# A change to a kernel

A Trainium2 kernel in raw Bass. Each change is traced through the code before it is run; then its result is given, and at the end why.

## The inputs

From the reference program:

~~~python
D_MODEL = 1024
BATCH = 1
SEQ = 256
DEPTH = 1
PLE_DIM = 256
EPS = 1e-6
RET_HEADS = 4
RET_DK = 128
RET_DV = 128
RET_CHUNK = 128
SWA_HEADS = 8
SWA_KV_HEADS = 2
SWA_GROUP = SWA_HEADS // SWA_KV_HEADS
SWA_HD = 64
WINDOW = 128
N_GROUPS = 4
EXPERTS_PER_GROUP = 8
N_EXPERTS = N_GROUPS * EXPERTS_PER_GROUP
EXPERT_FF = 256
TOP_K = 2
RET_QK = RET_HEADS * RET_DK
RET_V = RET_HEADS * RET_DV
SWA_Q = SWA_HEADS * SWA_HD
SWA_KV = SWA_KV_HEADS * SWA_HD
IN_SPLITS = (RET_QK, RET_QK, RET_V, RET_V, SWA_Q, SWA_KV, SWA_KV, D_MODEL, D_MODEL)
IN_WIDTH = sum(IN_SPLITS)
DEPTH_2 = 2
CTX_LEN = 256
GRID_W = 64
N_BRANCHES = 3
NA_HEADS = 8
NA_HEAD_DIM = 64
NA_WIDTH = NA_HEADS * NA_HEAD_DIM
NA_WIN_H = 8
NA_WIN_W = 16
GM_GROUPS = 4
GM_CHUNK = 128
GM_GROUP_DIM = 128
GM_WIDTH = GM_GROUPS * GM_GROUP_DIM
MLA_HEADS = 8
MLA_Q_RANK = 256
MLA_KV_RANK = 128
MLA_NOPE = 64
MLA_ROPE = 32
MLA_V = 64
MLA_QK = MLA_NOPE + MLA_ROPE
ROPE_AXIS_PAIRS = MLA_ROPE // 4
ROPE_THETA = 10000.0
def setup_inputs(seed=0):
    out = dict(first_inputs(seed))
    for name, value in second_inputs(seed + 1).items():
        if name != "x":
            out[name + "_2"] = value
    return out
def setup_inputs(seed=0):
    import zlib
    import numpy as np
    out = dict(_drawn_inputs(seed))
    spreads = {}
    factors = {'ret_gn_g': 3.67,
     'q_norm_g': 4.237,
     'k_norm_g': 4.325,
     'b_router_group': 3.081,
     'b_router_expert': 2.678,
     'ple_gate_norm_g': 8.0,
     'ple_norm_g': 6.32,
     'ctx_2': 3.168,
     'g_norm1_2': 8.0,
     'g_norm2_2': 5.313,
     'na_q_gain_2': 8.0,
     'na_k_gain_2': 8.0,
     'na_rpb_2': 43.308,
     'gm_ln_g_2': 8.0,
     'gm_ln_b_2': 8.0,
     'gm_b_s_2': 8.0,
     'mla_cq_gain_2': 8.0,
     'mla_ckv_gain_2': 8.0,
     'mla_w_uq_2': 2.936,
     'mla_q_gain_2': 8.0,
     'mla_k_gain_2': 8.0,
     'attn_sinks': 8.0}
    for name, (base, spread) in spreads.items():
        noise = np.random.default_rng([zlib.crc32(name.encode()), seed]).standard_normal(out[name].shape)
        drawn = base * np.exp(spread * noise) if base else spread * noise
        out[name] = jnp.asarray(drawn.astype(out[name].dtype))
    for name, factor in factors.items():
        out[name] = (out[name] * factor).astype(out[name].dtype)
    return out
~~~

## The kernel

This version passes the check below. Parts that the changes do not touch are left out, as marked.

~~~python
from contextlib import ExitStack
import numpy as np
import concourse.bass as bass
from concourse import mybir
F32 = mybir.dt.float32
F32R = mybir.dt.float32r
ALU = mybir.AluOpType
ACT = mybir.ActivationFunctionType
AX = mybir.AxisListType
P = 128
D = 1024
KD = D // P
S = 256
ST = S // P
EPS = 1e-6
NEG = -1e30
RET_H, RET_D = 4, 128
SWA_H, SWA_D, SWA_KV = 8, 64, 2
N_GROUPS, PER_GROUP, FF = 4, 8, 256
# ... lines 20 to 24 left out
MLA_H, MLA_QK, MLA_NOPE, MLA_ROPE, MLA_V = 8, 96, 64, 32, 64
FFN = 4 * D
HEADS = [h + kind * MLA_H for h in range(MLA_H) for kind in range(2)]
C1 = dict(rq=0, rk=512, rv=1024, rg=1536, sq=2048, sk=2560, sv=2688, gates=2816)
# ... lines 29 to 40 left out
N_VEC = _n
LC_G, LC_B, LC_WS, LC_BS, N_LC = 0, 512, 1024, 1536, 2048
RING = 3
SLOT = 2048
CHUNK = 1024
BUFS = 3
FIRST = 2
# ... lines 48 to 50 left out
ACC = 4
# ... lines 52 to 56 left out
LANES = P // LANE
ROUNDS = 12
TWO = (3, 5, 7, 9, 11)
# ... lines 60 to 64 left out
def experts_of(r):
    if r == 0:
        return list(range(LANES))
    first = LANES + 3 * (r - 1) - sum(x < r for x in TWO)
# ... lines 69 to 73 left out
class Plan:
    def __init__(self):
        self.blocks = []
        self.block_at = {}
        self.block_end = {}
        self.tiles = []
        self.tile_at = {}
        self.freed = {}
        self.read = {"act": 0, "dve": 0}
        self.chunks = []
        self.chunk_end = []
        self.chunk_tile = []
        self.parts = 0
        self.floor = 0
        self.floors = []
        self.banks = tuple(range(ACC))
        self.turn = 0
        self.bank_at = {}
        self.before = []
        self.last_on = {}
    def rotate(self, banks):
        self.banks = banks
        self.turn = len(self.tiles)
    def block(self, name, source, kt, cols):
        self.block_at[name] = len(self.blocks)
# ... lines 99 to 105 stand in the diff
        self.tile_at[name] = at
        self.tiles.append((name, reader))
        self.read[reader] += 1
        self.freed[name] = (reader, self.read[reader])
        if block is not None:
            self.block_end[block] = ("tile", len(self.tiles))
# ... lines 112 to 117 left out
    def fm(self, names, source, reader, behind=None):
        for i in range(0, len(names), 2):
            n = min(2, len(names) - i)
            name = "w_" + names[i]
            self.block(name, source[:, i * P:(i + n) * P], KD, n * P)
            for j in range(n):
                self.tile(names[i + j], reader)
                self.chunk(name, 0, KD, j * P, P, ("tile", len(self.tiles)), len(self.tiles))
                for extra in (behind or {}).get(i + j, []):
                    self.tile(*extra)
    def fm_half(self, names, source, reader):
        name = "w_" + names[0]
        self.block(name, source, KD // 2, 4 * P)
        for c in range(2):
            for j in range(2):
                self.tile(names[2 * c + j], reader)
            self.chunk(name, 0, KD // 2, c * 2 * P, 2 * P, ("tile", len(self.tiles)), len(self.tiles))
# ... lines 135 to 142 left out
        for hf in range(2):
# ... lines 144 to 149 left out
            end = ("part", self.parts) if q < 3 else ("tile", len(self.tiles))
# ... lines 151 to 153 left out
    def finish(self):
        need, last, land = [], 0, []
        for b, (name, *_) in enumerate(self.blocks):
            if b >= RING:
                kind, count = self.block_end[self.blocks[b - RING][0]]
                if kind == "tile":
                    last = max(last, count)
            land.append(last)
        last = 0
        for i, (b, *_) in enumerate(self.chunks):
            last = max(last, land[b], self.floors[i])
            if i >= BUFS:
                last = max(last, self.chunk_tile[i - BUFS])
            need.append(last)
# ... lines 168 to 179 stand in the diff
    first, n = {"q": (0, 4), "cq": (4, 2), "u": (6, 4 if l == 0 else 2)}[name]
    return {j: [(f"B{l}norm{first + j}", "act")] for j in range(n)}
def make_plan(t):
    plan = Plan()
    plan.tile("n_mix", "act")
    w = t["w_in"]
    at = lambda name, n=512: w[:, C1[name]:C1[name] + n]
    plan.fm(four("sq"), at("sq"), "act")
    plan.fm(["sk0", "sk1"], t["w_sk"], "act")
    plan.tm("sv", at("sv", P), ST, P, "act")
    plan.fm(four("rq"), at("rq"), "act", {j: [(f"hn1_{j}", "act")] for j in range(3)})
    plan.fm(four("rk")[0:2], at("rk")[:, 0:2 * P], "act")
# ... lines 192 to 209 stand in the diff
    plan.tile("router", "act")
    plan.chunk("w_router", 0, KD, 0, 36, ("tile", len(plan.tiles)), len(plan.tiles))
    plan.tile("logits", "dve")
    plan.n_before_moe = len(plan.blocks)
# ... lines 214 to 217 left out
        L = f"B{l}"
        tok = 2 * S if l == 0 else S
        w = t["w_in_2"][l]
        at = lambda name, n=512: w[:, C2[name]:C2[name] + n]
# ... lines 222 to 259 left out
def program(nc, t, out):
    plan = make_plan(t)
    ctx = ExitStack()
    with ctx:
# ... lines 264 to 270 left out
        def sem(name):
            return ctx.enter_context(nc.semaphore(name))
        X = sb("X", [P, KD, 2 * S])
# ... lines 274 to 276 left out
        A, AR = views("A", [P, 16384], "AR", [P, 16384])
        BR = sb("BR", [P, 4096])
        SQ = sb("SQ", [P, 2, 512])
        SCR, CR = views("SCR", [P, BUFS * 2 * CHUNK], "CR", [P, BUFS, 2, CHUNK])
        R = sb("R", [P, 2, 512])
        TMP = sb("TMP", [P, 2, 512])
        CST = sb("CST", [P, 3, P])
        VEC = sb("VEC", [P, N_VEC])
        LC = sb("LC", [P, N_LC])
        ROPE = sb("ROPE", [P, 2 * S + 2 * P])
        MOD = sb("MOD", [P, 2, 48, 2])
# ... lines 288 to 294 left out
        EPS_COL = VEC[:, 0:1]
# ... lines 296 to 302 left out
        NS = cut(4096, KD, 512)
        NS2 = cut(0, KD, 512)
        RQ, RK, RV, RG = cut(0, 4, S), cut(1024, 4, S), cut(2048, ST, 512), cut(3072, 4, S)
        QK, SV, YR, YS = cut(4096, 6, S), cut(5632, ST, P), cut(5888, 4, S), cut(6912, 4, S)
        RSM = cut(7936, 2, 384)
        BRET = BR[:, 0:1536].rearrange("p (h n) -> p h n", h=RET_H)
        BSWA = BR[:, 1536:3584].rearrange("p (h n) -> p h n", h=SWA_H)
        XS = cut(0, 2, KD * P).rearrange("p g (d n) -> p g d n", d=KD)
        YHI, YLO = AR[:, 2048:3072], AR[:, 3072:4096]
# ... lines 312 to 334 left out
        RX, at = {}, 0
# ... lines 336 to 354 left out
        loaded_in = sem("loaded_in")
        landed = [sem(f"weights_landed{i}") for i in range(RING)]
        loaded_x = sem("loaded_x")
        part_used, hi_done, lo_done = sem("part_used"), sem("chunk_high_done"), sem("chunk_split")
        norm_hi = sem("norm_high_done")
        summed = sem("squares_summed")
        tile_ready = sem("tile_ready")
        freed = {"act": sem("tile_freed_by_act"), "dve": sem("tile_freed_by_dve")}
        phase = {e: sem(f"phase_{e}") for e in ("pe", "act", "dve")}
# ... lines 364 to 370 stand in the diff
        scores_ready, negmax, exp_done, probs = (sem("scores_ready"), sem("negmax_ready"), sem("exp_done"),
                                                 sem("probs_ready"))
        pt_ready, pt_copied, o_ready, o_stored = (sem("pt_ready"), sem("pt_copied"), sem("o_ready"),
                                                  sem("o_stored"))
        branch_hi, branch_split = sem("branch_high"), sem("branch_split")
        merged, merged_hi, merged_split = sem("merged"), sem("merged_high"), sem("merged_split")
# ... lines 377 to 411 left out
        def lens(l):
            T = 2 * S if l == 0 else S
            return dict(
# ... lines 415 to 419 left out
                Y=BR[:, 0:KD * T].rearrange("p (k n) -> p k n", k=KD))
        KRB, KRF, KRG, KRM = PS[:, 4, :], PS[:, 5, :], A[:, 10240:10752], A[:, 10752:11264]
        def part(at, n, T):
# ... lines 423 to 428 left out
        def merged_parts(k, T):
            lo = 4096 if T == S else (8192 if k < 4 else 12288 - 4 * T)
            hi = 8192 if T == S else 4096
            return AR[:, hi + k * T:hi + k * T + T], AR[:, lo + k * T:lo + k * T + T]
# ... lines 433 to 447 left out
        def lane_weights(n, at):
            W, O = pair_lanes(n // 2), over_pair(n // 2)[:, n % 2 * CHUNK + at:n % 2 * CHUNK + at + 512]
# ... lines 450 to 474 left out
        def bank_of(name):
            return PS[:, plan.bank_at[name], :]
# ... lines 477 to 490 left out
        BANDS = ["rk2", "rk3", "rv", "rg0", "rg1", "rg2", "rg3"]
# ... lines 492 to 607 left out
        def _(gp):
# ... lines 609 to 633 left out
            gp.wait_ge(merged_split, KD)
# ... lines 635 to 641 left out
            for st in range(2):
                gp.dma_start(SCM[st], t["c_rows"][:, st * D:st * D + D]).then_inc(c_between, 16)
            gp.wait_ge(tile_ready, plan.tile_at["B0mix3"] + 1)
            for n in range(MOD_EARLY, MOD_TILES):
                load_mod(0, n)
            gp.wait_ge(tile_ready, plan.tile_at["B0out7"] + 1)
            gp.dma_start(BR[:, 2 * D:4 * D], t["c_rows"]).then_inc(c_again, 16)
# ... lines 649 to 653 left out
            gp.dma_start(BR[:, :], t["na_bias"][1]).then_inc(bias1_loaded, 16)
        @block.tensor
# ... lines 656 to 662 stand in the diff
                pe.drain().then_inc(phase["pe"], 1)
                for e in ("act", "dve"):
                    pe.wait_ge(phase[e], ph[0])
            def end_phase():
                ph[0] += 1
                pe.drain().then_inc(phase["pe"], 1)
            def open_tile(name):
                before = plan.before[plan.tile_at[name]]
                if before is not None:
                    reader, count = plan.freed[plan.tiles[before][0]]
                    pe.wait_ge(freed[reader], count)
                return bank_of(name)
            def weights(name):
                n = plan.block_at[name]
                _, _, kt, cols = plan.blocks[n]
                pe.wait_ge(landed[n % RING], 16 * (n // RING + 1))
                return ring[:, n % RING, 0:kt * cols].rearrange("p (k n) -> p k n", k=kt)
            def fm(W, tile, c0, M, rhs, kt, T):
                bank = open_tile(tile)
                for k in range(kt):
                    mm = pe.matmul(bank[0:M, 0:T], W[:, k, c0:c0 + M], rhs(k), start=(k == 0), stop=(k == kt - 1))
                mm.then_inc(tile_ready, 1)
            def split_weights():
                i = c["chunk"]
                c["chunk"] += 1
                pe.wait_ge(lo_done, i + 1)
                return chunk_views(i)[1:]
            def product(bank, w, x, k, start, stop, skip=False):
                (wh, wl), (xh, xl) = w, x
                pe.matmul(bank, wh, xh, start=start, stop=False, skip_group_check=skip)
                pe.matmul(bank, wh, xl, start=False, stop=False, skip_group_check=skip)
                return pe.matmul(bank, wl, xh, start=False, stop=stop, skip_group_check=skip)
            def fm3(tile, T, x=None):
# ... lines 696 to 703 stand in the diff
            def fm3_first(tiles, T):
                banks = [open_tile(tile) for tile in tiles]
                W = [split_weights() for _ in tiles]
                for k in range(KD):
                    pe.wait_ge(normed, waits.pop(0))
                    for bank, w in zip(banks, W):
                        mm = product(bank[:, 0:T], [part[:, k, :] for part in w], (HH[:, k, 0:T], HL[:, k, 0:T]),
                                     k, k == 0, k == KD - 1)
                        if k == KD - 1:
                            mm.then_inc(tile_ready, 1)
            opened = []
            def context_half(tile):
                bank, W = open_tile(tile), split_weights()
# ... lines 717 to 721 left out
            def other_half(tiles):
                for k in range(KD):
                    pe.wait_ge(normed, waits.pop(0))
# ... lines 725 to 729 left out
            def tm3(name, n, cols):
                banks = [open_tile(f"{name}{j}") for j in range(n)]
                for q in range(4):
                    W = split_weights()
# ... lines 734 to 743 left out
            def tm3_small(name, n, cols, bias=None):
                W = split_weights()
# ... lines 746 to 783 left out
            def attention_steps(units, L):
# ... lines 785 to 788 left out
                def scores(p):
# ... lines 790 to 797 left out
                    for u in us:
                        bank, bias = score_bank(u0 + u, L), units[u]["bias"]
# ... lines 800 to 802 left out
                def turn(p):
# ... lines 804 to 816 left out
                def values(p):
                    bank = value_bank(p0 + p, L)
                    pe.wait_ge(pt_copied, u0 + 2 * p + 2)
                    if L == "A" and p:
                        pe.wait_ge(o_stored, p0 + p)
                    elif p0 + p >= 2:
                        pe.wait_ge(o_stored, p0 + p - 1)
# ... lines 824 to 831 left out
            def attention(units, L):
                scores, turn, values = attention_steps(units, L)
# ... lines 834 to 836 left out
                for p in range(n_pairs):
                    turn(p)
                    if p + 2 < n_pairs:
                        scores(p + 2)
# ... lines 841 to 851 stand in the diff
                            if j % 2 == 0:
                                W = split_weights()
                            at = slice((j % 2) * P, (j % 2) * P + P)
                            for k in range(4):
                                if hf == 0 and j == 0:
                                    c["branch"] += 1
                                    pe.wait_ge(branch_split, c["branch"])
# ... lines 859 to 870 stand in the diff
            h_ready(1)
            fm3_first([f"sq{j}" for j in range(FIRST)], S)
            for j in range(FIRST, 4):
                fm3(f"sq{j}", S)
            for j in range(SWA_KV):
                fm3(f"sk{j}", S)
            tm3_small("sv", ST, P)
            for j in range(4):
                fm3(f"rq{j}", S)
                if j < 3:
                    head_sums([f"hn1_{j}"])
            for j in range(2):
                fm3(f"rk{j}", S)
            band_scores, band_turn, band_values = attention_steps(swa_units(), "A")
# ... lines 885 to 890 stand in the diff
                if name == "rv":
                    tm3("rv", ST, 512)
                else:
# ... lines 894 to 932 stand in the diff
            def embed(v):
# ... lines 934 to 954 left out
            W = split_weights()
# ... lines 956 to 1182 left out
        def _(act):
            ph = [0]
            c = dict(step=0, squares=0, rstd=0, hn=0, hnr=0, ml=0, unit=0, gate=0, x=0, chunk=0, scaled=0, merged=0)
            def next_phase():
                ph[0] += 1
                act.drain().then_inc(phase["act"], 1)
                for e in ("pe", "dve"):
                    act.wait_ge(phase[e], ph[0])
# ... lines 1191 to 1194 left out
            def split(name, most=10 ** 6):
                while c["chunk"] < min(plan.split_by[plan.tile_at[name]], most):
                    i = c["chunk"]
                    c["chunk"] += 1
                    b = plan.chunks[i][0]
                    act.wait_ge(landed[b % RING], 16 * (b // RING + 1))
                    if i >= BUFS:
                        kind, count = plan.chunk_end[i - BUFS]
                        act.wait_ge(tile_ready if kind == "tile" else part_used, count)
                    src, hi, _ = chunk_views(i)
                    act.activation(hi, src, ACT.Copy).then_inc(hi_done, 1)
            def bank(name):
# ... lines 1207 to 1214 stand in the diff
            def ln_exp():
                act.preload_act_table_set("natural_log_exp_and_others")
            def norm_square(k, src, sq, x_tiles=None):
                if x_tiles:
                    split(x_tiles(k))
# ... lines 1220 to 1230 stand in the diff
                        behind[k]()
                    for st in range(T // S):
                        at = slice(st * S, st * S + S)
                        c["scaled"] += 1
                        act.wait_ge(scaled, c["scaled"])
                        if shift is None:
                            act.activation(HH[:, k, at], where[:, k, at], ACT.Copy).then_inc(norm_hi, 1)
                        else:
                            act.activation(HH[:, k, at], where[:, k, at], ACT.Identity, bias=shift(st, k)
                                           ).then_inc(norm_hi, 1)
            def evacuate(name, dst, func=ACT.Copy, M=P, T=512):
                act.activation(dst, bank(name)[0:M, 0:T], func).then_inc(freed["act"], 1)
# ... lines 1243 to 1284 left out
            def merge(L, ys, Y, T):
                n = len(ys)
                def merged_high(k):
                    c["merged"] += 1
                    act.wait_ge(merged, c["merged"])
                    act.activation(merged_parts(k, T)[0], Y[:, k, 0:T], ACT.Copy).then_inc(merged_hi, 1)
                for b in range(n):
                    for hf in range(2):
                        if L == "B0" and b == 0 and hf:
# ... lines 1294 to 1299 stand in the diff
                                if L == "A" and b == 0:
                                    act.wait_ge(ret_done, j + 1)
                                act.activation(branch_parts(b, T)[0][:, j, :], ys[b][:, j, 0:T], ACT.Copy
                                               ).then_inc(branch_hi, 1)
                            if b or hf:
# ... lines 1305 to 1315 stand in the diff
            for j in range(4):
                evacuate(f"sq{j}", QK[:, j, :], T=S)
                if 1 <= j <= ST:
                    if j == 1:
                        act.wait_ge(loaded_c, 16)
                    act.activation(SC[:, j - 1, :], SC[:, j - 1, :], ACT.Silu).then_inc(silu_c, 1)
# ... lines 1322 to 1326 left out
            act.wait_ge(freed["act"], plan.freed[f"sk{SWA_KV - 1}"][1])
            qk = QK.rearrange("p j n -> p (j n)")
            for j in range(4):
                if j < 3:
                    act.activation(SQ[:, j % 2, :], qk[:, j * 512:j * 512 + 512], ACT.Square).then_inc(hn_sq, 1)
                evacuate(f"rq{j}", RQ[:, j, :], T=S)
                if j < 3:
                    if j == 2:
                        act.wait_ge(hn_done, 1)
                    inverse_root(f"hn1_{j}", R[:, 1 - j % 2, :], 1.0 / 64, 512).then_inc(hn_rstd, 1)
            c["hn"] = 3
# ... lines 1338 to 1343 stand in the diff
                if name == "rv":
                    for j in range(ST):
                        evacuate(f"rv{j}", RV[:, j, :])
                else:
                    evacuate(name, (RK if name[1] == "k" else RG)[:, int(name[2]), :], T=S)
                for u in (2 * p + 2, 2 * p + 3):
                    band_expo(u)
                if p:
# ... lines 1352 to 1377 stand in the diff
            norm_high(S, where=NS2, behind={2: lambda: copy_ple(0), 4: lambda: copy_ple(1)})
            act.activation(LT, bank("router")[0:36, 0:S], ACT.Identity, bias=SM[0:36, 256:257]).then_inc(freed["act"], 1)
            act.wait_ge(freed["act"], plan.freed["router"][1])
            act.nop().then_inc(logits_copied, 1)
# ... lines 1382 to 1388 left out
            act.activation(RX["gexp"], RX["gsub"], ACT.Exp).then_inc(router_exp, 1)
# ... lines 1390 to 1392 left out
            act.activation(RX["ratio"], RX["dist"], ACT.Exp).then_inc(router_exp, 1)
# ... lines 1394 to 1473 left out
            for l in range(2):
# ... lines 1475 to 1522 left out
                def square(n):
                    i = HEADS[n]
                    Ti = T if i < MLA_H else 512
                    M = MLA_QK if i < MLA_H else MLA_NOPE
# ... lines 1527 to 1529 left out
                    act.activation(SQ[0:M, n % 2, 0:Ti], bank(f"{L}raw{i}")[0:M, 0:Ti], ACT.Square).then_inc(ml_sq, 1)
                square(0)
                for n, i in enumerate(HEADS):
# ... lines 1533 to 1537 left out
                    inverse_root(f"{L}ss{i}", R[:, n % 2, 0:Ti], 1.0 / MLA_QK, Ti).then_inc(ml_rstd, 1)
# ... lines 1539 to 1541 left out
                next_phase()
                attention(mla_units(l), L, True)
                next_phase()
                merge(L, [b["YN"], b["U"], b["YM"]], b["Y"], T)
# ... lines 1546 to 1553 stand in the diff
                def up(g):
                    for j in range(GT):
# ... lines 1556 to 1562 left out
                        act.wait_ge(freed["act"], plan.freed[name][1])
# ... lines 1564 to 1575 left out
        def _(dve):
# ... lines 1577 to 1579 left out
            def next_phase():
                ph[0] += 1
                dve.drain().then_inc(phase["dve"], 1)
                for e in ("pe", "act"):
                    dve.wait_ge(phase[e], ph[0])
# ... lines 1585 to 1588 left out
            def split(name, most=10 ** 6):
                while c["chunk"] < min(plan.split_by[plan.tile_at[name]], most):
                    c["chunk"] += 1
                    dve.wait_ge(hi_done, c["chunk"])
                    src, hi, lo = chunk_views(c["chunk"] - 1)
                    dve.tensor_tensor(lo, src, hi, ALU.subtract).then_inc(lo_done, 1)
            def bank(name):
                split(name)
                dve.wait_ge(tile_ready, plan.tile_at[name] + 1)
                return bank_of(name)
# ... lines 1599 to 1611 left out
            def norm(n, src, dst, T, gain, r=0):
                wait_rstd()
                for k in range(n):
                    dve.scalar_tensor_tensor(out=dst(k), in0=src(k), scalar=gain(k), in1=R[:, r, 0:T],
                                             op0=ALU.mult, op1=ALU.mult).then_inc(normed, 1)
                c["normed"] += n
# ... lines 1618 to 1641 left out
            def norm_modulated(T, n, l, shift_tile, where=NS):
                norm_split(T, lambda st, k: MA[:, n, st, k:k + 1],
                           lambda st, k: MOD[:, l, shift_tile + k, st:st + 1], where)
# ... lines 1645 to 1683 left out
            def merge(L, ys, Y, T):
                n = len(ys)
                def merged_rest(k):
                    c["merged_hi"] += 1
                    dve.wait_ge(merged_hi, c["merged_hi"])
                    hi, lo = merged_parts(k, T)
                    dve.tensor_tensor(lo, Y[:, k, 0:T], hi, ALU.subtract).then_inc(merged_split, 1)
                for b in range(n):
                    for j in range(4):
# ... lines 1693 to 1697 left out
                                          ).then_inc(branch_split, 1)
                        if L == "B0" and b:
# ... lines 1700 to 1714 stand in the diff
                            dve.tensor_tensor(dst, SG[:, j, 0:T], ps, ALU.mult).then_inc(freed["dve"], 1)
                            own(name)
                            if b:
                                ins = dve.tensor_tensor(y, y, TMP[:, j % 2, 0:T], ALU.add)
                                if b == n - 1:
# ... lines 1720 to 1733 stand in the diff
                    return x.rearrange("p (t o) -> p t o", o=1).broadcast_to([P, ST, n])
                def priority(n):
                    return VEC[:, at + 8 - n:at + 8].rearrange("p (o e) -> p o e", o=1).broadcast_to([P, ST, n])
# ... lines 1737 to 1739 left out
                dve.tensor_copy(RX["logits"], bank("logits")[:, 0:36 * ST]).then_inc(freed["dve"], 1)
# ... lines 1741 to 1756 left out
                first, second = tiles("first", PER_GROUP), tiles("second", PER_GROUP)
# ... lines 1758 to 1838 left out
            def modulate_next(l):
                if c["mod"][l] == len(steps[l]):
                    return
                n, st = steps[l][c["mod"][l]]
# ... lines 1843 to 1860 left out
            def modulation_bias(l, n0, n1):
                b0 = VEC_AT["bmod"][0] + MOD_TILES * l
                for st in range(2):
                    last = n1 if l == 0 or st == 0 else min(n1, 2 * KD)
# ... lines 1865 to 1873 left out
            for j, name in enumerate(four("sq") + ["sk0", "sk1", "sv0", "sv1"]):
                split(name)
                if 2 <= j:
                    modulate_next(0)
            qk = QK.rearrange("p j n -> p (j n)")
            for i in range(3):
                split(f"hn1_{i}")
                dve.wait_ge(hn_rstd, i + 1)
                x = qk[:, i * 512:i * 512 + 512]
# ... lines 1883 to 1929 stand in the diff
                                              op0=ALU.mult, op1=ALU.mult))
                dve.scalar_tensor_tensor(out=YR[:, hd, :], in0=YR[:, hd, :], scalar=vec("ret_b", hd),
                                         in1=RG[:, hd, :], op0=ALU.add, op1=ALU.mult).then_inc(ret_done, 1)
            YA = BR[:, 0:KD * S].rearrange("p (k n) -> p k n", k=KD)
            merge("A", [YR, YS], YA, S)
            for j in range(KD):
# ... lines 1936 to 1939 left out
                dve.tensor_tensor(X[:, j, 0:S], X[:, j, 0:S], bank(name)[:, 0:S], ALU.add).then_inc(freed["dve"], 1)
                own(name)
                c["x"] += 1
                dve.nop().then_inc(x_ready, 1)
# ... lines 1944 to 2038 left out
            for l in range(2):
# ... lines 2040 to 2119 left out
                def scale(n):
# ... lines 2121 to 2159 left out
                for j in range(KD):
                    split(f"{L}out{j}")
# ... lines 2162 to 2169 stand in the diff
                        dve.wait_ge(hid_sq, hid0 + g * GT + j + 1)
                        dve.wait_ge(hid_hi, hid0 + g * GT + j + 1)
                        hi, lo = hidden(g, j, T)
                        dve.tensor_tensor(lo, SQ[:, j % 2, 0:T], hi, ALU.subtract).then_inc(hid_ready, 1)
                    for j in range(GT):
                        name = f"{L}up{g * GT + j}"
                        split(name)
                        dve.wait_ge(freed["act"], plan.freed[name][1])
# ... lines 2178 to 2180 left out
                        dve.tensor_tensor(SQ[:, j % 2, 0:T], relu, relu, ALU.mult).then_inc(hid_sq, 1)
# ... lines 2182 to 2292 left out
        w_in=i["w_in"][0],
# ... lines 2294 to 2315 left out
~~~

## The check

Each version is built for the chip and then run in the instruction-level simulator with its race detector on. The run must end, and the outputs must be finite and agree with the reference within bounds. A version can fail by a data race, a semaphore race, a deadlock, NaN or inf, wrong values, a read of memory that it has not written, or a refusal by the build. The simulator fills memory that was never written with NaN and refuses most reads of bytes that still belong to an earlier tile.

## Change 1, to the kernel above

~~~diff
--- before.py
+++ after.py
@@ -99,7 +99,7 @@
         self.blocks.append((name, source, kt, cols))
     def tile(self, name, reader, block=None):
         at = len(self.tiles)
-        bank = self.banks[(at - self.turn) % len(self.banks)] if len(self.banks) < ACC else at % ACC
+        bank = self.banks[(at - self.turn) % len(self.banks)]
         self.bank_at[name] = bank
         self.before.append(self.last_on.get(bank))
         self.last_on[bank] = at
@@ -168,12 +168,20 @@
         self.split_by = [sum(n <= t for n in need) for t in range(len(self.tiles))]
 def four(name, j0=0):
     return [f"{name}{j0 + j}" for j in range(4)]
-def merge_blocks(plan, L, w_in, gates, w_o, T):
+def merge_blocks(plan, L, w_in, gates, w_o, T, behind=None):
     for b, w in enumerate(w_o):
         for hf in range(2):
             c = gates + b * D + hf * 512
-            plan.fm(four(f"{L}gate{b}{hf}"), w_in[:, c:c + 512], "act")
-            plan.fm_half(four(f"{L}o{b}{hf}"), w[:, hf * 512:hf * 512 + 512], "dve")
+            last = b == len(w_o) - 1 and hf == 1
+            if last:
+                plan.rotate(tuple(range(2 * ACC)))
+                plan.fm_half(four(f"{L}o{b}{hf}"), w[:, hf * 512:hf * 512 + 512], "dve")
+            plan.fm(four(f"{L}gate{b}{hf}"), w_in[:, c:c + 512], "act", behind if b == hf == 0 else None)
+            if b == hf == 0:
+                plan.rotate(tuple(range(ACC)))
+            if not last:
+                plan.fm_half(four(f"{L}o{b}{hf}"), w[:, hf * 512:hf * 512 + 512], "dve")
+    plan.rotate(tuple(range(ACC)))
 def out_blocks(plan, L, w):
     plan.fm([f"{L}out{j}" for j in range(KD)], w, "dve")
 def norms_behind(l, name):
@@ -192,18 +200,10 @@
     plan.rotate((0, 1))
     plan.fm(four("rk")[2:4], at("rk")[:, 2 * P:4 * P], "act")
     plan.tm("rv", at("rv"), ST, 512, "act")
-    plan.fm(four("rg"), at("rg"), "act")
-    plan.rotate(tuple(range(ACC)))
-    plan.tile("ret_s0", "dve")
-    for h in range(RET_H):
-        if h + 1 < RET_H:
-            plan.tile(f"ret_s{h + 1}", "dve")
-        plan.tile(f"ret_y{h}", "act")
-    for j in range(2):
-        plan.tile(f"ret_mean{j}", "dve")
-    for j in range(2):
-        plan.tile(f"ret_var{j}", "act")
-    merge_blocks(plan, "A", w, C1["gates"], [t["w_ret_o"], t["w_swa_o"]], S)
+    plan.fm(four("rg"), at("rg"), "act", {j: [(f"ret_s{j}", "dve"), (f"ret_y{j}", "act")] for j in range(RET_H)})
+    plan.rotate(tuple(range(2 * ACC)))
+    merge_blocks(plan, "A", w, C1["gates"], [t["w_ret_o"], t["w_swa_o"]], S,
+                 {0: [("ret_mean0", "dve"), ("ret_mean1", "dve")], 1: [("ret_var0", "act"), ("ret_var1", "act")]})
     out_blocks(plan, "A", t["w_out"])
     plan.tile("n_ffn", "act")
     plan.block("w_router", t["w_r"], KD, 36)
@@ -364,7 +364,7 @@
         act_step, dve_step = sem("act_step"), sem("dve_step")
         squares, rstd, scaled, normed = sem("squares"), sem("rstd"), sem("scaled"), sem("normed")
         silu_c, evac = sem("silu_c"), sem("evacuated")
-        masked = sem("ret_masked")
+        masked, gated = sem("ret_masked"), sem("ret_gate_ready")
         ret_done = sem("retention_done")
         centred, varsq = sem("ret_centred"), sem("ret_varsq")
         hn_sq, hn_rstd = sem("head_squares"), sem("head_rstd")
@@ -656,7 +656,6 @@
         def _(pe):
             ph = [0]
             c = dict(squares=0, summed=0, normed=0, evac=0, hn=0, ml=0, unit=0, merged=0, chunk=0, branch=0)
-            out_waits = []
             waits = []
             def next_phase():
                 ph[0] += 1
@@ -696,8 +695,6 @@
                 bank = open_tile(tile)
                 W = split_weights()
                 for k in range(KD):
-                    if out_waits:
-                        pe.wait_ge(merged_split, out_waits.pop(0))
                     rhs = x(k) if x else (HH[:, k, 0:T], HL[:, k, 0:T])
                     mm = product(bank[:, 0:T], [w[:, k, :] for w in W], rhs, k, k == 0, k == KD - 1)
                 mm.then_inc(tile_ready, 1)
@@ -841,11 +838,12 @@
                     if p:
                         values(p - 1)
                 values(n_pairs - 1)
-            def merge(L, n, T):
+            def merge(L, n, T, first=0):
                 for b in range(n):
                     yh, yl = branch_parts(b, T)
                     for hf in range(2):
-                        for j in range(4):
+                        last = b == n - 1 and hf == 1
+                        for j in range(4 if last else first if b == hf == 0 else 0, 4):
                             fm3(f"{L}gate{b}{hf}{j}", T)
                         for j in range(4):
                             bank = open_tile(f"{L}o{b}{hf}{j}")
@@ -859,12 +857,20 @@
                                 mm = product(bank[:, 0:T], [w[:, k, at] for w in W], (yh[:, k, :], yl[:, k, :]), k,
                                              k == 0, k == 3)
                             mm.then_inc(tile_ready, 1)
+                        for j in range(4 if last else 0):
+                            fm3(f"{L}gate{b}{hf}{j}", T)
             def project_out(L, T):
-                for j in range(KD):
-                    if j == 0:
-                        for k in range(KD):
-                            c["merged"] += 1
-                            out_waits.append(c["merged"])
+                banks = [open_tile(f"{L}out{j}") for j in range(FIRST)]
+                W = [split_weights() for _ in range(FIRST)]
+                for k in range(KD):
+                    c["merged"] += 1
+                    pe.wait_ge(merged_split, c["merged"])
+                    for bank, w in zip(banks, W):
+                        mm = product(bank[:, 0:T], [part[:, k, :] for part in w], merged_parts(k, T), k, k == 0,
+                                     k == KD - 1)
+                        if k == KD - 1:
+                            mm.then_inc(tile_ready, 1)
+                for j in range(FIRST, KD):
                     fm3(f"{L}out{j}", T, lambda k: merged_parts(k, T))
             pe.wait_ge(loaded_x, 48)
             norm_sums("n_mix", KD, ns(S), S)
@@ -885,6 +891,19 @@
             pe.wait_ge(loaded_in, 16 * 3)
             pe.wait_ge(freed["act"], plan.freed["rq3"][1])
             pe.wait_ge(hn_done, 3)
+            def ret_scores(hd):
+                if hd == 0:
+                    pe.wait_ge(freed["act"], plan.freed["rv1"][1])
+                bank = open_tile(f"ret_s{hd}")
+                pe.matmul(bank[:, 0:S], RK[:, hd, 0:P], RQ[:, hd, :], start=True, stop=True)
+                pe.matmul(bank[:, S:S + P], RK[:, hd, P:S], RQ[:, hd, P:S], start=True, stop=True
+                          ).then_inc(tile_ready, 1)
+            def ret_values(hd):
+                bank = open_tile(f"ret_y{hd}")
+                pe.wait_ge(masked, hd + 1)
+                pe.matmul(bank[:, 0:S], RV[:, 0, hd * P:hd * P + P], RSM[:, hd % 2, 0:S], start=True, stop=False)
+                pe.matmul(bank[:, P:S], RV[:, 1, hd * P:hd * P + P], RSM[:, hd % 2, S:S + P], start=False, stop=True
+                          ).then_inc(tile_ready, 1)
             band_scores(0)
             band_scores(1)
             for p, name in enumerate(BANDS):
@@ -894,39 +913,31 @@
                     fm3(name, S)
                 if p:
                     band_values(p - 1)
+                if name[1] == "g":
+                    ret_scores(p - 3)
                 band_turn(p)
                 if p + 2 < SWA_H:
                     band_scores(p + 2)
-            pe.wait_ge(freed["act"], plan.freed["rv1"][1])
-            def ret_scores(hd):
-                bank = open_tile(f"ret_s{hd}")
-                pe.matmul(bank[:, 0:S], RK[:, hd, 0:P], RQ[:, hd, :], start=True, stop=True)
-                pe.matmul(bank[:, S:S + P], RK[:, hd, P:S], RQ[:, hd, P:S], start=True, stop=True
-                          ).then_inc(tile_ready, 1)
-            ret_scores(0)
-            for hd in range(RET_H):
-                if hd + 1 < RET_H:
-                    ret_scores(hd + 1)
-                if hd == 0:
-                    band_values(SWA_H - 2)
-                    band_turn(SWA_H - 1)
-                bank = open_tile(f"ret_y{hd}")
-                pe.wait_ge(masked, hd + 1)
-                pe.matmul(bank[:, 0:S], RV[:, 0, hd * P:hd * P + P], RSM[:, hd % 2, 0:S], start=True, stop=False)
-                pe.matmul(bank[:, P:S], RV[:, 1, hd * P:hd * P + P], RSM[:, hd % 2, S:S + P], start=False, stop=True
-                          ).then_inc(tile_ready, 1)
-            band_values(SWA_H - 1)
-            pe.wait_ge(evac, 1)
+                if name[1] == "g":
+                    ret_values(p - 3)
             yr = YR.rearrange("p h n -> p (h n)")
+            fm3("Agate000", S)
+            band_values(SWA_H - 2)
+            band_turn(SWA_H - 1)
+            pe.wait_ge(freed["act"], plan.freed[f"ret_y{RET_H - 1}"][1])
             for j in range(2):
                 pe.matmul(open_tile(f"ret_mean{j}"), ONES, yr[:, j * 512:j * 512 + 512], start=True, stop=True
                           ).then_inc(tile_ready, 1)
+            fm3("Agate001", S)
+            band_values(SWA_H - 1)
             for j in range(2):
                 bank = open_tile(f"ret_var{j}")
                 pe.wait_ge(varsq, j + 1)
                 pe.matmul(bank, ONES, SQ[:, j, :], start=True, stop=True).then_inc(tile_ready, 1)
-            end_phase()
-            merge("A", 2, S)
+            fm3("Agate002", S)
+            pe.wait_ge(o_stored, SWA_H)
+            fm3("Agate003", S)
+            merge("A", 2, S, 4)
             project_out("A", S)
             norm_tail("n_ffn", ns(S, NS2), S)
             h_ready(1)
@@ -1207,8 +1218,11 @@
                 split(name)
                 act.wait_ge(tile_ready, plan.tile_at[name] + 1)
                 return bank_of(name)
-            def inverse_root(name, r, inv, T, M=P):
-                act.activation(r, bank(name)[0:M, 0:T], ACT.Ln, bias=VEC[0:M, 0:1], scale=inv
+            def inverse_root(name, r, inv, T, M=P, split_first=True):
+                if split_first:
+                    split(name)
+                act.wait_ge(tile_ready, plan.tile_at[name] + 1)
+                act.activation(r, bank_of(name)[0:M, 0:T], ACT.Ln, bias=VEC[0:M, 0:1], scale=inv
                                ).then_inc(freed["act"], 1)
                 act.wait_ge(freed["act"], plan.freed[name][1])
                 return act.activation(r, r, ACT.Exp, scale=-0.5)
@@ -1220,11 +1234,11 @@
                     c["x"] += 1
                     act.wait_ge(x_ready, c["x"])
                 act.activation(sq(k), src(k), ACT.Square).then_inc(squares, 1)
-            def norm(tile, n, src, sq, T, inv, x_tiles=None, r=0, k0=0):
+            def norm(tile, n, src, sq, T, inv, x_tiles=None, r=0, k0=0, split_first=True):
                 ln_exp()
                 for k in range(k0, n):
                     norm_square(k, src, sq, x_tiles)
-                inverse_root(tile, R[:, r, 0:T], inv, T).then_inc(rstd, 1)
+                inverse_root(tile, R[:, r, 0:T], inv, T, split_first=split_first).then_inc(rstd, 1)
             def norm_high(T, shift=None, where=NS, behind={}):
                 for k in range(KD):
                     if k in behind:
@@ -1294,6 +1308,10 @@
                             act.wait_ge(c_between, 32)
                             for st in range(2):
                                 act.activation(SCM[st], SCM[st], ACT.Silu).then_inc(silu_between, 1)
+                        last = b == n - 1 and hf == 1
+                        for j in range(4 if last else 0):
+                            split(f"{L}o{b}{hf}{j}")
+                            merged_high(j)
                         for j in range(4):
                             split(f"{L}gate{b}{hf}{j}")
                             if hf == 0:
@@ -1305,11 +1323,9 @@
                                 prev = f"{L}o{b if hf else b - 1}{1 - hf}{j}"
                                 act.wait_ge(freed["dve"], plan.freed[prev][1])
                             evacuate(f"{L}gate{b}{hf}{j}", SG[:, j, 0:T], ACT.Sigmoid, T=T)
-                            if b == n - 1 and hf:
-                                merged_high(j)
-                for j in range(4):
-                    split(f"{L}o{n - 1}1{j}")
-                    merged_high(4 + j)
+                            if last and j:
+                                merged_high(3 + j)
+                merged_high(7)
             act.wait_ge(loaded_x, 48)
             norm("n_mix", KD, lambda k: X[:, k, 0:S], lambda k: NS[:, k, 0:S], S, 1.0 / D)
             norm_high(S)
@@ -1338,6 +1354,7 @@
             for j in range(2):
                 evacuate(f"rk{j}", RK[:, j, :], T=S)
             band_expo, band_copy, band_store = attention_steps(swa_units(), "A")
+            split(BANDS[0])
             for u in range(2):
                 band_expo(u)
             for p, name in enumerate(BANDS):
@@ -1352,26 +1369,29 @@
                     band_store(p - 1)
                 for u in (2 * p, 2 * p + 1):
                     band_copy(u)
+                if name[1] == "g":
+                    act.wait_ge(tile_ready, plan.tile_at[f"ret_y{p - 3}"] + 1)
+                    act.activation(YR[:, p - 3, :], bank_of(f"ret_y{p - 3}")[:, 0:S], ACT.Copy
+                                   ).then_inc(freed["act"], 1)
+            split("Agate000")
             band_store(SWA_H - 2)
             for u in (2 * SWA_H - 2, 2 * SWA_H - 1):
                 band_copy(u)
-            for hd in range(RET_H):
-                act.activation(YR[:, hd, :], bank(f"ret_y{hd}")[:, 0:S], ACT.Copy).then_inc(freed["act"], 1)
-            band_store(SWA_H - 1)
-            act.drain().then_inc(evac, 1)
+            act.wait_ge(freed["act"], plan.freed["rg3"][1])
+            act.activation(RG, RG, ACT.Silu).then_inc(gated, 1)
             yr = YR.rearrange("p h n -> p (h n)")
             for j in range(2):
                 act.wait_ge(centred, j + 1)
                 act.activation(SQ[:, j, :], yr[:, j * 512:j * 512 + 512], ACT.Square).then_inc(varsq, 1)
+            ln_exp()
+            split("Agate001")
+            band_store(SWA_H - 1)
             for j in range(2):
                 inverse_root(f"ret_var{j}", R[:, j, :], 1.0 / RET_D, 512).then_inc(rstd, 1)
-            act.wait_ge(freed["act"], plan.freed["rg3"][1])
-            act.activation(RG, RG, ACT.Silu)
-            split("Agate000")
-            next_phase()
+            split("Agate003")
             act.dma_start(IOTA.rearrange("p g n -> p (g n)"), t["iota"]).then_inc(iota_loaded, 16)
             merge("A", [YR, YS], BR[:, 0:KD * S].rearrange("p (k n) -> p k n", k=KD), S)
-            norm("n_ffn", KD, lambda k: X[:, k, 0:S], lambda k: NS2[:, k, 0:S], S, 1.0 / D, lambda k: f"Aout{k}")
+            norm("n_ffn", KD, lambda k: X[:, k, 0:S], lambda k: NS2[:, k, 0:S], S, 1.0 / D, lambda k: f"Aout{min(k + 1, KD - 1)}")
             def copy_ple(v):
                 act.wait_ge(ple_ready, v + 1)
                 act.activation(PLT[v], PS[:, 4 + (v + 2) % 4, :], ACT.Copy).then_inc(ple_copied, 1)
@@ -1546,8 +1566,8 @@
                 if l == 0:
                     act.wait_ge(mod_used, MOD_TILES)
                 norm(f"{L}n2", KD, lambda k: X[:, k, 0:T], lambda k: NS2[:, k, 0:T], T, 1.0 / D,
-                     lambda k: f"{L}out{k}")
-                norm_high(T, lambda st, k: MOD[:, l, 24 + k, st:st + 1], NS2)
+                     lambda k: f"{L}out{min(k + 1, KD - 1)}", split_first=False)
+                norm_high(T, lambda st, k: MOD[:, l, 24 + k, st:st + 1], NS2, {4: lambda: split(f"{L}n2")})
                 if l == 0:
                     act.wait_ge(c_again, 16)
                     act.activation(SC2, SC2, ACT.Silu).then_inc(silu_again, 1)
@@ -1700,15 +1720,21 @@
                             for _ in range(3):
                                 modulate_next(0)
                     for hf in range(2):
-                        if L == "B0" and hf:
+                        last = b == n - 1 and hf == 1
+                        if L == "B0" and hf and not last:
                             for j in range(4):
                                 split(f"{L}gate{b}{hf}{j}")
-                                for _ in range(3 if b else 4):
+                                for _ in range(4):
                                     modulate_next(0)
+                        for j in range(4 if last else 0):
+                            split(f"{L}o{b}{hf}{j}")
+                            merged_rest(j)
+                            if L == "B0" or L == "A" and j % 2:
+                                modulate_next(0)
                         for j in range(4):
                             name = f"{L}o{b}{hf}{j}"
                             gate = f"{L}gate{b}{hf}{j}"
-                            split(name)
+                            split(gate if last else name)
                             dve.wait_ge(freed["act"], plan.freed[gate][1])
                             ps, y = bank(name)[:, 0:T], Y[:, hf * 4 + j, 0:T]
                             dst = y if b == 0 else TMP[:, j % 2, 0:T]
@@ -1720,14 +1746,13 @@
                                     c["merged"] += 1
                                     ins.then_inc(merged, 1)
                                     dve.wait_ge(merged, c["merged"])
-                                    if hf:
-                                        merged_rest(j)
+                                    if last and j:
+                                        merged_rest(3 + j)
                                 else:
                                     step(ins)
-                            if L == "A" and (j % 2 or not hf):
+                            if L == "A" and (j % 2 or not hf) and not last or L == "B0" and last:
                                 modulate_next(0)
-                for j in range(4):
-                    merged_rest(4 + j)
+                merged_rest(7)
             def route():
                 at = VEC_AT["priority"][0]
                 def per_tile(x, n):
@@ -1883,47 +1908,51 @@
                 dve.scalar_tensor_tensor(out=x, in0=x, scalar=vec("qn_g" if i < 2 else "kn_g"), in1=R[:, 1 - i % 2, :],
                                          op0=ALU.mult, op1=ALU.mult).then_inc(hn_done, 1)
             c["hn"] = 3
-            for name in four("rq") + four("rk")[0:2]:
+            for j, name in enumerate(four("rq") + four("rk")[0:2]):
                 split(name)
-                modulate_next(0)
+                if j < 3:
+                    modulate_next(0)
             band_maxima, band_normalise = attention_steps(swa_units(), "A")
+            split(BANDS[0])
+            dve.wait_ge(loaded_in, 16 * 3)
             for u in range(2):
                 band_maxima(u)
             for p, name in enumerate(BANDS):
+                for u in (2 * p, 2 * p + 1):
+                    band_normalise(u)
                 if name == "rv":
                     split("rv0")
                     split("rv1")
                 else:
                     split(name)
-                for u in (2 * p, 2 * p + 1):
-                    band_normalise(u)
+                if name[1] == "g":
+                    hd = p - 3
+                    ps = bank_of(f"ret_s{hd}")
+                    dve.wait_ge(tile_ready, plan.tile_at[f"ret_s{hd}"] + 1)
+                    if hd >= 2:
+                        dve.wait_ge(tile_ready, plan.tile_at[f"ret_y{hd - 2}"] + 1)
+                    dve.tensor_tensor(RSM[:, hd % 2, :], BRET[:, hd, :], ps[:, 0:384], ALU.mult).then_inc(masked, 1)
+                    dve.wait_ge(masked, hd + 1)
+                    dve.nop().then_inc(freed["dve"], 1)
                 for u in (2 * p + 2, 2 * p + 3):
                     band_maxima(u)
-                for _ in range(1 if p < 2 else 3 if name == "rv" else 0):
+                for _ in range(4 if name == "rv" else 1 if name[1] == "g" else 0):
                     modulate_next(0)
             for u in (2 * SWA_H - 2, 2 * SWA_H - 1):
                 band_normalise(u)
-            dve.wait_ge(loaded_in, 16 * 3)
-            for hd in range(RET_H):
-                name = f"ret_s{hd}"
-                ps = bank(name)
-                if hd >= 2:
-                    dve.wait_ge(tile_ready, plan.tile_at[f"ret_y{hd - 2}"] + 1)
-                dve.tensor_tensor(RSM[:, hd % 2, :], BRET[:, hd, :], ps[:, 0:384], ALU.mult).then_inc(masked, 1)
-                dve.wait_ge(masked, hd + 1)
-                dve.nop().then_inc(freed["dve"], 1)
+            split("Agate000")
             yr = YR.rearrange("p h n -> p (h n)")
             for j in range(2):
                 name = f"ret_mean{j}"
                 at = slice(j * 512, j * 512 + 512)
-                dve.scalar_tensor_tensor(out=yr[:, at], in0=bank(name), scalar=-1.0 / RET_D, in1=yr[:, at],
+                dve.wait_ge(tile_ready, plan.tile_at[name] + 1)
+                dve.scalar_tensor_tensor(out=yr[:, at], in0=bank_of(name), scalar=-1.0 / RET_D, in1=yr[:, at],
                                          op0=ALU.mult, op1=ALU.add).then_inc(freed["dve"], 1)
                 own(name)
                 dve.nop().then_inc(centred, 1)
-            split("Agate000")
-            next_phase()
-            split("Agate000")
+            split("Agate001")
             wait_rstd(2)
+            dve.wait_ge(gated, 1)
             for hd in range(RET_H):
                 r = R[:, hd // 2, (hd % 2) * S:(hd % 2) * S + S]
                 step(dve.scalar_tensor_tensor(out=YR[:, hd, :], in0=YR[:, hd, :], scalar=vec("ret_g", hd), in1=r,
@@ -2162,8 +2191,8 @@
                     if j >= 2:
                         add_square(j - 1, T, NS2)
                     residual(f"{L}out{j}", j, 16)
+                norm_modulated(T, 1, l, 24, NS2)
                 split(f"{L}n2")
-                norm_modulated(T, 1, l, 24, NS2)
                 hid0 = FFN // P * l
                 def up(g):
                     def rest(j):
~~~

### Trace

1. The diff, hunk by hunk.
 - `tile`: the bank rule becomes `self.banks[(at - self.turn) % len(self.banks)]`.
 - `merge_blocks`: the last block puts its `o` tiles before its gates on eight banks. The first block takes `behind`.
 - `make_plan`: `ret_s`/`ret_y` sit behind each `rg`, and `ret_mean`/`ret_var` sit behind `Agate000` and `Agate001`.
 - Semaphores: `gated` is added and the use of `evac` goes. PE `out_waits` goes.
 - PE: new `merge` and `project_out`, retention inside BANDS, and A gates among the statistics. `end_phase` goes.
 - ACT: `inverse_root` and `norm` gain `split_first`, `merge` is reordered, and the tail of the bands and retention changes.
 - DVE: `merge` is reordered, `modulate_next` calls move, retention goes into BANDS, and `next_phase` goes.
 - ACT and DVE: the second norm of each B layer splits at other points.

2. Banks of the retention tiles under `rotate((0, 1))`. rk2=0, rk3=1, rv0=0, rv1=1, rg0=0, ret_s0=1, ret_y0=0, rg1=1, ret_s1=0, ret_y1=1, rg2=0, and rg3=1, ret_s3=0, ret_y3=1. Does `ret_y0` overwrite rg0 too early? `open_tile` waits for `plan.freed["rg0"]`, which ACT increments in `evacuate(name, ...)` before its band work. rg1 waits for ret_s0, freed by the DVE nop after `masked`. These close.

3. RSM reuse at hd=2: DVE waits for tile_ready of `ret_y0` before writing slot 0, and PE has waited for `masked`. The first `ret_scores` waits for rv1 freed, and rk3 is evacuated before rv1 on ACT. YR is written by ACT, and PE waits for `ret_y3` freed before the means. Closed.

4. Banks after `rotate(tuple(range(2 * ACC)))`. `fm` appends each extra right after its gate, so Agate000=0, ret_mean0=1, ret_mean1=2, Agate001=3, ret_var0=4, ret_var1=5, Agate002=6, Agate003=7. PE issues them in that order. Bank 7 comes after `pe.wait_ge(o_stored, SWA_H)`, bank 6 after `band_values(7)`, which waits for `pt_copied` 16. `score_bank` and `value_bank` are left out, so nothing is claimed from them.

5. The last merge block. `o110..3` take banks 0..3 and the gates 4..7. For b=1, hf=0 the `o` tiles are on 0..3, since each group of four keeps the cycle aligned, and DVE frees them in its hf=0 loop. ACT calls `merged_high(0..3)` for the four `merged` increments of hf=0. At gate j=1 it does `merged_high(4)`, which waits for the fifth `merged`. DVE produces that at j=0 once gate110 is evacuated. DVE at j=1 runs `merged_rest(4)` after ACT's fifth `merged_hi`. At j=3 both do 6, and both end with 7. No cycle here.

6. Modulation counts. Before the merge the old calls are 6+2+3=11 and the new are 3+4+4=11. In the A merge both give 12. In B0 the old is 16+24=40, and the new is 16+16+4+4=40. Equal.

7. The `freed` counters. `tile` numbers each reader's tiles in plan order: `self.read[reader] += 1`, then `self.freed[name] = (reader, self.read[reader])`. The semaphore counts increments in the engine's own order. Do the two orders agree on ACT? For rg and ret_y they do: rg0, ret_y0, rg1, ret_y1, up to rg3, ret_y3. Let ret_y3 have count m, with m increments made once its copy finishes.

8. The next ACT-read tiles in the plan are Agate000=m+1, Agate001=m+2, ret_var0=m+3, ret_var1=m+4, Agate002=m+5, Agate003=m+6. The means are DVE-read and do not count.

9. ACT's code after the band loop runs `split("Agate000")`, `band_store(6)`, two `band_copy` calls, then the wait for rg3 freed (m-1), which passes. Next come the Silu with `gated`, two squares with `varsq`, `ln_exp()`, `split("Agate001")`, `band_store(7)`, then `inverse_root("ret_var0", ...)`. `split` only copies weights and increments `hi_done`. No `evacuate("Agate00…")` stands there. Both gates are evacuated only inside `merge("A", ...)`, which ACT reaches later.

10. In `inverse_root("ret_var0")`, `act.activation(... ACT.Ln ...).then_inc(freed["act"], 1)` brings the semaphore to m+1. Then `act.wait_ge(freed["act"], plan.freed[name][1])` asks for m+3. Could another increment supply two? Every increment of `freed["act"]` is an ACT read of a tile, and this queue is stopped at the wait. The bodies of `attention_steps` are left out. Their band banks are not plan tiles, and extra increments there would shift every planned count, such as `plan.freed["rq3"]`. PE and DVE show no increments of `freed["act"]`.

11. Was it consistent before? The old plan had ret_y0..3, ret_var0, ret_var1 and then the gates. ret_var0 was m+1 there, so the same wait passed at once. Moving the variance tiles behind Agate001 creates the gap of two. The similar `hn1_0` has no gap, because rq0 is evacuated before its `inverse_root`.

12. What follows: ACT never issues the Exp nor `rstd`, so DVE stops in `wait_rstd(2)`. PE can go through the A gates on banks 6 and 7 and then needs branch parts that ACT never writes. The waits are static and every schedule reaches them.

13. Other places. `project_out` opens banks 0 and 1 and takes each `merged_split` before its k. The B norm's earlier `norm_modulated` is matched by ACT's `behind` split at k=4. Both lie after the stop. Before the stop, the printed lines order the new accesses of YR, RSM, RG and SQ.

14. Weighing: the count mismatch on `freed["act"]` is certain and is met in layer A before the merge. A collision with hidden band banks is only possible. The forecast is a hang with ACT waiting for m+3 at a value of m+1.

Verdict before the run: it deadlocks (chance of passing: 4 in 100).

### Result

The version deadlocked.

~~~text
DeadlockException: Deadlock detected!
simulate(): machine quiescent with 8 timeline(s) still parked — deadlock:
  Core 0: ACT waits for an instruction of its own.
  Core 0: ACT is stuck at I-12873 (Activation, kernel.py:1228): tile_freed_by_act (Sem111) is 31 and must be >= 33. ACT I-12875 (Activation, kernel.py:1225) would add 1, but comes 1 instruction after this wait, on the same engine; 247 more instructions would add to it.
  Core 0: PE is stuck at I-1822 (EventSemaphore, just before kernel.py:691): chunk_split (Sem107) is 27 and must be >= 28. DVE I-16393 (TensorTensor, kernel.py:1614) would add 1, but comes 11 instructions after I-16375, where DVE is stuck; 300 more instructions would add to it.
  Core 0: SP is stuck at I-93 (DMACopy, kernel.py:554): chunk_split (Sem107) is 27 and must be >= 29. DVE I-16393 (TensorTensor, kernel.py:1614) would add 1, but comes 11 instructions after I-16375, where DVE is stuck; 300 more instructions would add to it.
  Core 0: DVE is stuck at I-16375 (EventSemaphore, just before kernel.py:1958): rstd (Sem119) is 1 and must be >= 3. ACT I-12873 (Activation, kernel.py:1228) would add 1, but ACT is stuck at it; 7 more instructions would add to it.
  Core 0: PL is stuck at I-562 (DMACopy, kernel.py:613): w_mod_used (Sem216) is 8 and must be >= 9. DVE I-16409 (EventSemaphore, just before kernel.py:1741) would add 1, but comes 21 instructions after I-16375, where DVE is stuck; 87 more instructions would add to it.
~~~

## Trying a fix

Steps 7 to 11 found it: ACT's `tile_freed_by_act` is 31 (m+1) and `ret_var0` asks for 33 (m+3). Tile order must stay PE's, so the repair renumbers the six `freed` counts in ACT's order; this also corrects `Ao000`'s early wait on `Agate000`.

~~~diff
--- before.py
+++ after.py
@@ -205,4 +205,7 @@
     merge_blocks(plan, "A", w, C1["gates"], [t["w_ret_o"], t["w_swa_o"]], S,
                  {0: [("ret_mean0", "dve"), ("ret_mean1", "dve")], 1: [("ret_var0", "act"), ("ret_var1", "act")]})
+    first_freed = plan.freed["Agate000"][1]
+    for i, name in enumerate(["ret_var0", "ret_var1"] + four("Agate00")):
+        plan.freed[name] = ("act", first_freed + i)
     out_blocks(plan, "A", t["w_out"])
     plan.tile("n_ffn", "act")
~~~

The variances take 31 and 32, and `Agate000` to `Agate003` take 33 to 36, as ACT increments them. `rstd` then reaches 3 and DVE goes on. PE now waits for 33 before `Ao000` reuses bank 0, and ACT's gate evacuation needs only work that PE has already issued. The total is unchanged, so later counts hold. The main risk is a race behind the stop: the phase barrier is gone, and the places of SG, IOTA and the branch parts are left out. Chance of passing: 76 in 100.

The patched version passed the check.

The run confirms that renumbering closes the deadlock and that nothing behind it failed the check; the patched version was not run on a chip. The patch cures the fault and gives up nothing: PE's wait for 33 is order that bank 0 needs. The forecast's "needs only work that PE has already issued" is false: `act.wait_ge(ret_done, j + 1)` also needs DVE. The order of the six names is kept by hand.

## Why change 1 failed

The deciding rule comes from the code: `tile` gives each reader cumulative counts in plan order, while the semaphore counts that engine's reads in execution order. Before the change the plan listed both variance tiles ahead of the gates, as ACT reads them. A chip would hang too: the missing increments stand later on ACT's own queue, which the Trainium skill's PSUM page calls strict FIFO.

The trace in hindsight. The forecast was right. Steps 7 to 10 decided it, with m recounted as 30. Step 12 is false in "then needs branch parts that ACT never writes": the gates end at chunk 27, and PE parks earlier, in `split_weights` for the first `o` chunk, ahead of any `branch_split` wait. Step 10's doubt about extra increments in the omitted `attention_steps` is settled, since the reported value is exactly m plus the one Ln. Its example is false: ACT evacuates `rq3` before any band work, so extra increments in the bands could not upset `plan.freed["rq3"]`, only the counts of tiles read later. Step 4 left the band banks open; the deadlock does not settle them, but the patched version ran to the end with the race detector on and no collision was reported.

To carry over. When tiles are moved in a plan that hands out cumulative semaphore counts per reader, list that reader's tiles in plan order beside the engine's actual reads, and test every wait on those counts, the engine's own and the other engines'.
